# A change to a kernel

A Trainium2 kernel in Tile for eight cores. Each change is traced through the code before it is run; then its result is given, and at the end why.

## The inputs

From the reference program:

~~~python
D_MODEL = 2048
BATCH = 1
SEQ = 256
DEPTH = 1
GRID_W = 64
N_MEM = 256
HEAD_DIM = 128
NA_HEADS = 8
NA_WIN_ROWS = 8
NA_WIN_COLS = 16
SG_GROUPS = 4
SG_CHUNK = 128
MEM_HEADS = 4
D_NA = NA_HEADS * HEAD_DIM
D_SG = SG_GROUPS * HEAD_DIM
D_MEM = MEM_HEADS * HEAD_DIM
D_MIX = D_NA + D_SG + D_MEM
D_IN = 3 * D_NA + 2 * D_SG + D_MEM
D_FF = 5632
EPS = 1e-6
NEG_INF = -1e30
kernel_name = "hybrid_natten_gmlp_memxattn_macaron"
_drawn_inputs = setup_float32
def setup_float32(seed: int = 0) -> dict:
    key = jax.random.key(0)
    ks = jax.random.split(key, 32)
    L = DEPTH
    def nrm(k, shape, scale):
        return jax.random.normal(k, shape, jnp.float32) * scale
    def gain(k, shape):
        return 1.0 + 0.05 * jax.random.normal(k, shape, jnp.float32)
    return {
        "x": nrm(ks[0], (BATCH, SEQ, D_MODEL), 1.0),
        "mem": nrm(ks[1], (BATCH, N_MEM, D_MODEL), 1.0),
        "ffn1_norm_pre": gain(ks[2], (L, D_MODEL)),
        "ffn1_w_gate_up": nrm(ks[3], (L, D_MODEL, 2 * D_FF), D_MODEL ** -0.5),
        "ffn1_w_down": nrm(ks[4], (L, D_FF, D_MODEL), D_FF ** -0.5),
        "ffn1_norm_post": gain(ks[5], (L, D_MODEL)),
        "mix_norm_pre": gain(ks[6], (L, D_MODEL)),
        "mem_norm": gain(ks[7], (L, D_MODEL)),
        "w_in": nrm(ks[8], (L, D_MODEL, D_IN), D_MODEL ** -0.5),
        "w_mem_kv": nrm(ks[9], (L, D_MODEL, 2 * D_MEM), D_MODEL ** -0.5),
        "na_rpb": nrm(ks[10], (L, NA_HEADS, 2 * NA_WIN_ROWS - 1, 2 * NA_WIN_COLS - 1), 0.1),
        "sg_ln_gain": gain(ks[11], (L, SG_GROUPS, HEAD_DIM)),
        "sg_ln_bias": nrm(ks[12], (L, SG_GROUPS, HEAD_DIM), 0.02),
        "sg_w_spatial": nrm(ks[13], (L, SG_GROUPS, SG_CHUNK, SG_CHUNK), SG_CHUNK ** -0.5),
        "sg_b_spatial": nrm(ks[14], (L, SG_GROUPS, SG_CHUNK), 0.02),
        "out_norm_na": gain(ks[15], (L, D_NA)),
        "out_norm_sg": gain(ks[16], (L, D_SG)),
        "out_norm_mem": gain(ks[17], (L, D_MEM)),
        "w_out": nrm(ks[18], (L, D_MIX, D_MODEL), D_MIX ** -0.5),
        "mix_norm_post": gain(ks[19], (L, D_MODEL)),
        "ffn2_norm_pre": gain(ks[20], (L, D_MODEL)),
        "ffn2_w_gate_up": nrm(ks[21], (L, D_MODEL, 2 * D_FF), D_MODEL ** -0.5),
        "ffn2_w_down": nrm(ks[22], (L, D_FF, D_MODEL), D_FF ** -0.5),
        "ffn2_norm_post": gain(ks[23], (L, D_MODEL)),
        "final_norm": gain(ks[24], (L, D_MODEL)),
    }
def setup_float32(seed=0):
    import zlib
    import numpy as np
    out = dict(_drawn_inputs(seed))
    spreads = {}
    factors = {'sg_ln_gain': 3.228,
     'sg_ln_bias': 8.0,
     'sg_b_spatial': 8.0,
     'out_norm_sg': 3.215,
     'out_norm_mem': 3.365,
     'ffn2_norm_post': 3.634}
    for name, (base, spread) in spreads.items():
        noise = np.random.default_rng([zlib.crc32(name.encode()), seed]).standard_normal(out[name].shape)
        drawn = base * np.exp(spread * noise) if base else spread * noise
        out[name] = __import__('jax').numpy.asarray(drawn.astype(out[name].dtype))
    for name, factor in factors.items():
        out[name] = (out[name] * factor).astype(out[name].dtype)
    return out
def setup_inputs():
    return {k: jnp.asarray(v).astype(jnp.bfloat16) for k, v in setup_float32(0).items()}
~~~

## The kernel

This version passes the check below.

~~~python
from concourse import bass, mybir
from concourse.replica_groups import get_cc_xor_peer_info
BF = mybir.dt.bfloat16
F32 = mybir.dt.float32
A = mybir.AluOpType
AF = mybir.ActivationFunctionType
AX = mybir.AxisListType
ALL = [list(range(8))]
D = 2048
KT = 16
EPS = 1e-6
NEG = -1e30
SCALE = 128 ** -0.5
def input_shard_spec():
    return {"w_mem_kv": (None, None, ("core_a", "core_b", "hbm"))}
class K:
    def __init__(self, tc, ins, out):
        self.tc, self.nc, self.ins, self.out = tc, tc.nc, ins, out
    def consts(self):
        nc, cp = self.nc, self.cp
        self.ident = cp.tile([128, 128], BF, name="ident")
        nc.gpsimd.memset(self.ident[:], 0.0)
        nc.gpsimd.affine_select(out=self.ident[:], in_=self.ident[:], compare_op=A.not_equal, fill=1.0,
                                base=0, pattern=[[-1, 128]], channel_multiplier=1)
        self.flip = cp.tile([128, 128], BF, name="flip")
        nc.gpsimd.memset(self.flip[:], 0.0)
        for s in (63, 191):
            nc.gpsimd.affine_select(out=self.flip[:], in_=self.flip[:], compare_op=A.not_equal, fill=1.0,
                                    base=-s, pattern=[[1, 128]], channel_multiplier=1)
        nc.gpsimd.memset(self.flip[0:64, 64:128], 0.0)
        nc.gpsimd.memset(self.flip[64:128, 0:64], 0.0)
        self.bd = cp.tile([128, 16, 8], F32, name="bd")
        nc.gpsimd.memset(self.bd[:], 1.0 / D)
        nc.gpsimd.affine_select(out=self.bd[:], in_=self.bd[:], compare_op=A.is_ge, fill=0.0,
                                base=0, pattern=[[-8, 16], [0, 8]], channel_multiplier=1)
        nc.gpsimd.affine_select(out=self.bd[:], in_=self.bd[:], compare_op=A.is_ge, fill=0.0,
                                base=7, pattern=[[8, 16], [0, 8]], channel_multiplier=-1)
        self.mhalf = cp.tile([128, 16], F32, name="mhalf")
        nc.gpsimd.memset(self.mhalf[:], -0.5)
        self.bd16 = cp.tile([128, 16], F32, name="bd16")
        nc.gpsimd.tensor_scalar(out=self.bd16[:], in0=self.bd[:, :, 0], scalar1=D / 8.0, scalar2=None, op0=A.mult)
        self.ones128 = cp.tile([128, 128], F32, name="ones128")
        nc.gpsimd.memset(self.ones128[:], 1.0)
        self.ones = cp.tile([128, 1], BF, name="ones")
        nc.gpsimd.memset(self.ones[:], 1.0)
    def warm(self, n):
        ps = self.pacc.tile([128, 4, 128], F32, name="acc")
        for _ in range(n):
            self.nc.tensor.matmul(ps[:], self.ident[:], self.ident[:].unsqueeze(1).broadcast_to([128, 4, 128]), start=True, stop=True)
    def load(self, us, out, in_):
        self.loads.append((us, out, in_))
    def pull(self, us, after=None):
        while self.loads and us > 0:
            t, o, i = self.loads.pop(0)
            us -= t
            d = self.nc.sync.dma_start(out=o, in_=i)
            if after is not None:
                self.tc.add_manual_dep(d.ins, after.ins.name, mybir.DependencyInfo(
                    mybir.DependencyClass.Sync, mybir.DependencyReason.DATA), reason="load behind exchange")
                after = None
    def pull_all(self, tile, after=None):
        n = max([i + 1 for i, (_, o, _) in enumerate(self.loads) if o.tensor is tile[:].tensor], default=0)
        self.pull(sum(l[0] for l in self.loads[:n]) - 0.01 if n else 0, after)
    def load_x(self):
        nc, cp, q = self.nc, self.cp, self.nc.sync
        self.rows = cp.tile([16, 128], BF, name="rows")
        self.xin = [self.xp.tile([128, D], BF, name="xin") for _ in range(2)]
        for lo, n in ((0, 512), (512, 512), (1024, 1024)):
            q.dma_start(out=self.xin[0][:, lo:lo + n], in_=self.ins["x"][0, 0:128, lo:lo + n])
            if lo == 0:
                q.dma_start(out=self.rows[0:16, :], in_=self.ins["ffn1_norm_pre"][0].rearrange("(k f) -> k f", f=128))
    def load_x1(self):
        for j in range(2):
            self.nc.sync.dma_start(out=self.xin[1][:, j * 1024:(j + 1) * 1024], in_=self.ins["x"][0, 128:256, j * 1024:(j + 1) * 1024])
    def load_small1(self):
        nc, cp, ins, pid, grp = self.nc, self.cp, self.ins, self.pid, self.grp
        q = nc.sync
        self.rows2 = cp.tile([64, 128], BF, name="rows2")
        nc.gpsimd.memset(self.rows2[:], 0.0)
        self.memr = []
        for hf in range(2):
            t = cp.tile([128, 256], BF, name=f"memr{hf}")
            self.load(0.2, t[:], ins["mem"][0, bass.ds(pid * 16 + hf * 128, 16), :].rearrange("t (c f) -> t c f", f=256))
            self.memr.append(t)
        self.load_gain("mem_norm")
        self.load(0.1, self.rows2[32:33, :], ins["out_norm_na"][0:1, bass.ds(pid * 128, 128)])
        self.load(0.1, self.rows2[33:34, :], ins["out_norm_sg"][0:1, bass.ds(grp * 128, 128)])
        self.load(0.1, self.rows2[34:35, :], ins["out_norm_mem"][0:1, bass.ds(grp * 128, 128)])
        for p, n in ((35, "sg_ln_gain"), (36, "sg_ln_bias")):
            self.load(0.1, self.rows2[p:p + 1, :], ins[n][0, bass.ds(grp, 1), :])
        self.xres = []
        for hf in range(2):
            t = cp.tile([128, 256], BF, name=f"xres{hf}")
            self.load(0.1, t[:], ins["x"][0, bass.ds(pid * 16 + hf * 128, 16), :].rearrange("t (c f) -> t c f", f=256))
            self.xres.append(t)
        self.load_gain("ffn1_norm_post")
        self.load_gain("mix_norm_pre")
    def load_gain(self, n):
        t = self.cp.tile([128, 256], BF, name={"final_norm": "g_mem_norm", "ffn2_norm_pre": "memr0", "ffn2_norm_post": "memr1"}.get(n, "g_" + n))
        a = self.ins[n][0, 0:1]
        self.load(0.2, t[:], bass.AP(a.tensor, 0, [[0, 16], [256, 8], [1, 256]]))
        self.g[n] = t
    def load_small2(self):
        nc, cp, ins, pid, grp = self.nc, self.cp, self.ins, self.pid, self.grp
        self.bsb = cp.tile([128, 128], BF, name="bsb")
        self.wsr = cp.tile([128, 128], BF, name="wsr")
        for t, n in ((self.bsb, "sg_b_spatial"),):
            self.load(0.18, t[:], ins[n][0, bass.ds(grp, 1), :].broadcast_to([128, 128]))
        self.load(0.18, self.wsr[:], ins["sg_w_spatial"][0, bass.ds(grp, 1), :, :].rearrange("o p q -> (o p) q"))
        self.bmr = []
        a = ins["na_rpb"][0, bass.ds(pid, 1), 0:1, 0:1]
        for hf in range(2):
            t = cp.tile([128, 4, 64], BF, name=f"bmr{hf}")
            for rr in range(2):
                r = hf * 2 + rr
                src = bass.AP(a.tensor, a.offset + ((7 - r) * 31 - 48), [[1, 64], [31, 4], [1, 64]])
                self.load(0.18, t[rr * 64:(rr + 1) * 64], src)
            self.bmr.append(t)
    def col_gains(self, rows, name):
        nc = self.nc
        n = rows.shape[0]
        ps = self.ptp.tile([128, n], BF, name="tp")
        nc.tensor.transpose(ps[:], rows[:], self.ident[0:n, 0:n])
        t = self.cp.tile([128, n], F32, name=name)
        nc.vector.tensor_copy(t[:], ps[:])
        return t
    def prep_w(self):
        nc, cp = self.nc, self.cp
        ps = self.ptp.tile([128, 128], BF, name="tp")
        nc.tensor.transpose(ps[:], self.wsr[:], self.ident[:])
        self.wsT = cp.tile([128, 128], BF, name="wsT")
        nc.scalar.copy(self.wsT[:], ps[:])
        yield
        ps = self.ptp.tile([128, 128], F32, name="tp")
        nc.tensor.matmul(ps[:], self.onesb[:], self.wsT[:], start=True, stop=True)
        self.sbias = cp.tile([128, 128], F32, name="sbias")
        nc.vector.scalar_tensor_tensor(out=self.sbias[:], in0=ps[:], scalar=self.gcol2[:, 36:37], in1=self.bsb[:], op0=A.mult, op1=A.add)
        yield
    def col_mask(self):
        nc = self.nc
        self.cm = self.cp.tile([128, 64], BF, name="cm")
        nc.gpsimd.memset(self.cm[:], 0.0)
        for rr in range(2):
            v = self.cm[rr * 64:(rr + 1) * 64]
            nc.gpsimd.affine_select(out=v[:, 16:64], in_=v[:, 16:64], compare_op=A.is_gt, fill=NEG,
                                    base=8 - 16, pattern=[[-1, 48]], channel_multiplier=1)
            nc.gpsimd.affine_select(out=v[:, 0:48], in_=v[:, 0:48], compare_op=A.is_ge, fill=NEG,
                                    base=8, pattern=[[1, 48]], channel_multiplier=-1)
    def rsqrt(self, dst, src, n=1):
        self.nc.gpsimd.tensor_tensor(out=dst, in0=src, in1=self.mhalf[:, 0:n], op=A.pow)
    def transpose_x(self, hf, xT, gcol):
        nc = self.nc
        x = self.xin[hf]
        for k4 in range(4):
            ps = self.pacc.tile([128, 4, 128], BF, name="acc")
            for kk in range(4):
                k = k4 * 4 + kk
                nc.tensor.transpose(ps[:, kk, :], x[:, k * 128:(k + 1) * 128], self.ident[:])
            o = xT[:, k4 * 4:k4 * 4 + 4, hf * 128:(hf + 1) * 128]
            if k4 != 1:
                nc.vector.tensor_tensor(out=o, in0=ps[:], in1=gcol[:, k4 * 4:k4 * 4 + 4].unsqueeze(2).broadcast_to([128, 4, 128]), op=A.mult)
            else:
                for kk in range(4):
                    k = k4 * 4 + kk
                    nc.scalar.activation(o[:, kk, :], ps[:, kk, :], AF.Copy, scale=gcol[:, k:k + 1])
    def tok_r(self, x):
        nc = self.nc
        ss = self.sm.tile([128, 4], F32, name="nss", bufs=2)
        for i in range(2):
            j = self.bp.tile([128, 8, 128], BF, name="part", bufs=3)
            nc.scalar.activation(j[:].rearrange("p a b -> p (a b)"), x[:, i * 1024:(i + 1) * 1024], AF.Square, accum_out=ss[:, i:i + 1])
        nc.vector.tensor_tensor(out=ss[:, 2:3], in0=ss[:, 0:1], in1=ss[:, 1:2], op=A.add)
        nc.vector.tensor_scalar(out=ss[:, 1:2], in0=ss[:, 2:3], scalar1=1.0 / D, scalar2=EPS, op0=A.mult, op1=A.add)
        self.rsqrt(ss[:, 2:3], ss[:, 1:2])
        return ss[:, 2:3]
    def bcast_r(self, r, rbc):
        nc = self.nc
        dg = self.sm.tile([128, 128], F32, name="dg")
        nc.vector.tensor_scalar(out=dg[:], in0=self.ident[:], scalar1=r, scalar2=None, op0=A.mult)
        ps = self.ptp.tile([128, 128], F32, name="tp")
        nc.tensor.matmul(ps[:], self.ones128[:], dg[:], start=True, stop=True)
        nc.vector.tensor_copy(rbc, ps[:])
    def load_gu(self, wgu_d, first):
        nc, pid = self.nc, self.pid
        wgu = self.wp.tile([128, 16, 2, 704], BF, name="wgu")
        if first:
            v = wgu_d[0].rearrange("(k p) (h f) -> p k h f", p=128, h=2)
        else:
            v = wgu_d[0].rearrange("(c p i) (h f) -> p c i h f", p=128, i=2, h=2)
        for k in range(16):
            vk = v[:, k] if first else v[:, k // 2, k % 2]
            self.load(1.04, wgu[:, k], vk[:, :, bass.ds(pid * 704, 704)])
        return wgu
    def load_wd(self, wd_d, wd=None):
        nc, pid = self.nc, self.pid
        if wd is None:
            wd = self.wp.tile([128, 6, 2048], BF, name="wd")
            nc.gpsimd.memset(wd[0:64, 5, :], 0.0)
        for j in range(5):
            self.load(1.59, wd[:, j, :], wd_d[0, bass.ds(pid * 704 + 64 + j * 128, 128), :])
        self.load(0.8, wd[64:128, 5, :], wd_d[0, bass.ds(pid * 704, 64), :])
        return wd
    def gu(self, wgu, xk, rbc, hT, hf):
        nc = self.nc
        bank = [self.pacc.tile([128, 4, 128], F32, name="acc") for _ in range(3)]
        place = [(0, 0), (0, 1), (0, 2), (0, 3), (2, 0), (2, 1), (1, 0), (1, 1), (1, 2), (1, 3), (2, 2)]
        first, last = {0: 0, 1: 6, 2: 4}, {0: 3, 1: 9, 2: 10}
        wf = wgu[:].rearrange("p k h f -> p k (h f)")
        def mm(k, n):
            b, q = place[n]
            nc.tensor.matmul(bank[b][:, q, :], wf[:, k, n * 128:(n + 1) * 128], xk(k),
                             start=(k == 0 and first[b] == n), stop=(k == 15 and last[b] == n))
        for k in range(12):
            for n in range(11):
                mm(k, n)
            yield
        for b in (0, 2, 1):
            for k in range(12, 16):
                for n in range(11):
                    if place[n][0] == b:
                        mm(k, n)
            if b:
                yield
        tok = slice(hf * 128, hf * 128 + 128)
        t = self.sm.tile([128, 6, 128], F32, name="gt")
        t2 = self.sm.tile([128, 5, 128], F32, name="gt2")
        s = self.sm.tile([128, 6, 128], F32, name="gs")
        def scale(o, i, n):
            nc.vector.tensor_tensor(out=o, in0=i, in1=rbc.unsqueeze(1).broadcast_to([128, n, 128]), op=A.mult)
        scale(t[:, 0:4, :], bank[0][:], 4)
        scale(t[:, 4:6, :], bank[2][:, 0:2, :], 2)
        nc.scalar.activation(s[0:64, 0:5, :], t[64:128, 0:5, :], AF.Silu)
        nc.scalar.activation(s[64:128, 0:5, :], t[0:64, 1:6, :], AF.Silu)
        nc.scalar.activation(s[64:128, 5, :], t[0:64, 0, :], AF.Silu)
        scale(t2[:, 0:4, :], bank[1][:], 4)
        scale(t2[:, 4:5, :], bank[2][:, 2:3, :], 1)
        nc.vector.tensor_tensor(out=hT[:, 0:5, tok], in0=s[:, 0:5, :], in1=t2[:], op=A.mult)
        nc.vector.tensor_tensor(out=hT[64:128, 5, tok], in0=s[64:128, 5, :], in1=t[64:128, 5, :], op=A.mult)
    def down(self, wd, hT, hf, sems):
        nc, cc = self.nc, self.cc
        wv = wd[:].rearrange("p j (c i f) -> p j i c f", c=8, i=2)
        recv = self.recv[hf]
        for i in range(2):
            part = self.bp.tile([128, 8, 128], BF, name="part", bufs=3)
            for q, c0, n in ((0, 0, 4), (1, 4, 2), (1, 6, 2)):
                ps = self.pacc.tile([128, n * 128], F32, name="acc")
                for j in range(6):
                    nc.tensor.matmul(ps[:], hT[:, j, hf * 128:(hf + 1) * 128], wv[:, j, i, c0:c0 + n, :], start=(j == 0), stop=(j == 5))
                    if j == 2 and n == 4:
                        yield
                o = part[:, c0:c0 + n, :].rearrange("p c f -> p (c f)")
                if c0 < 6:
                    nc.scalar.copy(o, ps[:])
                else:
                    self.ev = nc.vector.tensor_copy(o, ps[:])
                if c0 == 6:
                    inc = cc.remote_dma_broadcast_einops(recv[:, :, i, :], part[:], remote_sem=sems[i],
                                                         rearrange="R (S p) c f -> S (p c) R f")
                    cc.wait_inc(sems[i], inc, acquire=[recv[:, :, i, :]])
                yield
    def row_r(self, cols, w, ps=None):
        nc = self.nc
        more = ps is not None
        if not more:
            ps = self.ptp.tile([128, 1], F32, name="tp")
        for n, c in enumerate(cols):
            nc.tensor.matmul(ps[:], self.bd[:].rearrange("p a b -> p (a b)"), c, start=(n == 0 and not more), stop=(n == len(cols) - 1))
        t = self.sm.tile([128, 2], F32, name="rr", bufs=4)
        nc.vector.tensor_scalar(out=t[:, 0:1], in0=ps[:], scalar1=w ** -2, scalar2=EPS * w ** -2, op0=A.mult, op1=A.add)
        self.rsqrt(t[:, 1:2], t[:, 0:1])
        return t[:, 1:2]
    def pre_res(self, hres, gnext):
        t = self.cp.tile([128, 256], F32, name="hresg", bufs=2)
        self.nc.gpsimd.tensor_tensor(out=t[:], in0=hres[:], in1=gnext[:], op=A.mult)
        return t
    def mean_parts(self, fg, hres, sl, ss, c):
        nc = self.nc
        j = self.sm.tile([128, 256], F32, name="s", bufs=2)
        nc.vector.tensor_tensor_reduce(out=j[:, sl], in0=fg[:, sl], in1=hres[:, sl], scale=2.0, scalar=0.0,
                                       op0=A.mult, op1=A.add, accum_out=ss[:, c + 1:c + 2])
        j = self.sm.tile([128, 256], BF, name="junkd", bufs=2)
        nc.scalar.activation(j[:, sl], fg[:, sl], AF.Square, accum_out=ss[:, c:c + 1])
    def chain(self, src, gpost, gnext, hres, hresg, w, sems, dst, rdst, keep, final):
        nc, cc = self.nc, self.cc
        ss = self.sm.tile([128, 8], F32, name="css", bufs=2)
        fg = self.sm.tile([128, 256], F32, name="fg", bufs=2)
        fgp = self.sm.tile([128, 256], F32, name="fgp", bufs=2)
        kind, f = src
        junk = self.sm.tile([128, 256], BF, name="junkc", bufs=2)
        bd = self.bd[:].rearrange("p a b -> p (a b)")
        psr = None
        split = final and keep == 1
        for i in range(2 if kind == "sum" else 1):
            if kind == "sum":
                sl = slice(i * 128, i * 128 + 128)
                ps = self.pacc.tile([128, 128], F32, name="acc")
                for r in range(8):
                    nc.tensor.matmul(ps[:], self.ident[:], f[:, r, i, :], start=(r == 0), stop=(r == 7))
                if i:
                    psr = self.ptp.tile([128, 1], F32, name="tp")
                    nc.tensor.matmul(psr[:], bd, ss[:, 0:1], start=True, stop=False)
                fi = ps[:]
            else:
                sl, fi = slice(0, 256), f[:]
            nc.scalar.activation(junk[:, sl], fi, AF.Square, accum_out=ss[:, i:i + 1])
            nc.vector.tensor_tensor(out=fg[:, sl], in0=fi, in1=gpost[:, sl], op=A.mult)
            last = ss[:, i:i + 1]
            if split:
                self.mean_parts(fg, hres, slice(i * 128, i * 128 + 128), ss, 2 + 2 * i)
                if i == 0:
                    nc.vector.tensor_tensor(out=fgp[:, sl], in0=fg[:, sl], in1=gnext[:, sl], op=A.mult)
            yield
        r = self.row_r([last], w, psr)
        if final and not split:
            self.mean_parts(fg, hres, slice(0, 256), ss, 2)
        sl = slice(128 if split else 0, 256)
        nc.vector.tensor_tensor(out=fgp[:, sl], in0=fg[:, sl], in1=gnext[:, sl], op=A.mult)
        if final:
            yield
            ps = self.ptp.tile([128, 2], F32, name="tp")
            for c in (2, 4)[:1 + split]:
                nc.tensor.matmul(ps[:], bd, ss[:, c:c + 2], start=(c == 2), stop=(c == 2 + 2 * split))
            m = self.sm.tile([128, 8], F32, name="mh", bufs=2)
            yield
            nc.vector.scalar_tensor_tensor(out=m[:, 3:4], in0=ps[:, 1:2], scalar=r, in1=self.hsq[:, keep:keep + 1], op0=A.mult, op1=A.add)
            nc.vector.tensor_tensor(out=m[:, 2:3], in0=r, in1=r, op=A.mult)
            nc.vector.scalar_tensor_tensor(out=m[:, 4:5], in0=ps[:, 0:1], scalar=m[:, 2:3], in1=m[:, 3:4], op0=A.mult, op1=A.add)
            nc.vector.tensor_scalar(out=m[:, 5:6], in0=m[:, 4:5], scalar1=0.0, scalar2=EPS, op0=A.max, op1=A.add)
            self.rsqrt(m[:, 6:7], m[:, 5:6])
            hg = self.sm.tile([128, 256], F32, name="s", bufs=2)
            nc.vector.scalar_tensor_tensor(out=hg[:], in0=fgp[:], scalar=r, in1=hresg[:], op0=A.mult, op1=A.add)
            yield
            o = self.bp.tile([128, 256], BF, name="fin", bufs=2)
            nc.vector.tensor_scalar(out=o[:], in0=hg[:], scalar1=m[:, 6:7], scalar2=None, op0=A.mult)
            w = 128 // len(sems)
            for n, sem in enumerate(sems):
                p = slice(w * n, w * n + w)
                inc = cc.remote_dma_broadcast_einops(dst[p], o[p], remote_sem=sem, repeat="R p f -> S p R f")
                cc.wait_inc(sem, inc, acquire=[dst[p]])
            yield
            return
        yield
        h = self.cp.tile([128, 256], F32, name=keep, bufs=2)
        hg = self.sm.tile([128, 256], BF, name="hg", bufs=2)
        nc.vector.scalar_tensor_tensor(out=hg[:], in0=fgp[:], scalar=r, in1=hresg[:], op0=A.mult, op1=A.add)
        junk = self.sm.tile([128, 256], BF, name="junkc", bufs=2)
        yield
        snd = self.bp.tile([128, 16, 8, 2], BF, name="snd", bufs=2)
        self.transpose_send(hg, snd)
        inc = cc.remote_dma_broadcast_einops(dst[:], snd[:].rearrange("p t c i -> p (t c i)"), remote_sem=sems[0],
                                             repeat="R p f -> S p R f")
        cc.wait_inc(sems[0], inc, acquire=[dst[:]])
        yield
        nc.vector.scalar_tensor_tensor(out=h[:], in0=fg[:], scalar=r, in1=hres[:], op0=A.mult, op1=A.add)
        nc.scalar.activation(junk[:], h[:], AF.Square, accum_out=ss[:, 2:3])
        yield
        r2 = self.row_r([ss[:, 2:3]], 1.0)
        m16 = self.sm.tile([128, 16], F32, name="m16", bufs=2)
        nc.vector.tensor_scalar(out=m16[:], in0=self.bd16[:], scalar1=r2, scalar2=None, op0=A.mult)
        yield
        ps = self.ptp.tile([128, 16], F32, name="tp")
        nc.tensor.matmul(ps[:], self.ones128[:], m16[:], start=True, stop=True)
        r16 = self.bp.tile([128, 16], F32, name="r16", bufs=2)
        self.ev = nc.vector.tensor_copy(r16[:], ps[:])
        inc = cc.remote_dma_broadcast_einops(rdst, r16[:], remote_sem=sems[1], repeat="R p f -> S p R f")
        cc.wait_inc(sems[1], inc, acquire=[rdst])
        self.hout = h
        yield
    def load_mixer(self):
        nc, half, grp = self.nc, self.half, self.grp
        w = self.ins["w_in"][0].rearrange("(c p i) f -> p c i f", p=128, i=2)
        self.win = self.wp.tile([128, 3, 8, 256], BF, name="win")
        self.wgrp = self.wp.tile([128, 3, 8, 128], BF, name="wgrp")
        for t, n, offs in ((self.win, 256, (0, 1024, 2048)), (self.wgrp, 128, (3584, 3072, 4096))):
            for s, off in enumerate(offs):
                v = t[:, s].rearrange("p (c i) f -> p i c f", i=2)
                for i in range(2):
                    self.load(0.73, v[:, i], w[:, bass.ds(half * 4, 4), i, bass.ds(grp * n + off, n)])
    def load_wkv(self):
        wk = self.ins["w_mem_kv"][0].rearrange("(c p i) f -> p c (i f)", p=128, i=2)
        self.wkv = self.wp.tile([128, 16, 128], BF, name="wkv")
        for c in range(0, 8, 4):
            self.load(0.75, self.wkv[:, 2 * c:2 * c + 8].rearrange("p (c i) f -> p c (i f)", i=2), wk[:, c:c + 4])
    def load_wout(self):
        nc, pid = self.nc, self.pid
        w = self.ins["w_out"][0].rearrange("(k p) f -> p k f", p=128)
        self.wout = self.wp.tile([128, 16, 256], BF, name="wout")
        for k in range(0, 16, 4):
            self.load(0.79, self.wout[:, k:k + 4], w[:, k:k + 4, bass.ds(pid * 256, 256)])
    def mem_gather(self, hf, sem):
        nc, cc = self.nc, self.cc
        x = self.memr[hf]
        ss = self.sm.tile([128, 1], F32, name="mss", bufs=2)
        junk = self.sm.tile([128, 256], BF, name="junkc", bufs=2)
        nc.scalar.activation(junk[:], x[:], AF.Square, accum_out=ss[:])
        yield
        r = self.row_r([ss[:]], 1.0)
        xn = self.sm.tile([128, 256], BF, name="hg", bufs=2)
        nc.vector.scalar_tensor_tensor(out=xn[:], in0=x[:], scalar=r, in1=self.g["mem_norm"][:], op0=A.mult, op1=A.mult)
        yield
        snd = self.bp.tile([128, 16, 8, 2], BF, name="snd", bufs=2)
        self.transpose_send(xn, snd)
        dst = self.memg[hf]
        inc = cc.remote_dma_broadcast_einops(dst, snd[:].rearrange("p t c i -> p (t c i)"), remote_sem=sem,
                                             repeat="R p f -> S p R f")
        cc.wait_inc(sem, inc, acquire=[dst])
        yield
    def transpose_send(self, hg, snd):
        nc = self.nc
        for i in range(2):
            ps = self.ptp.tile([128, 16, 8], BF, name="tp")
            nc.tensor.transpose(ps[:].rearrange("p t c -> p (t c)"), hg[:].rearrange("p (f i) -> p i f", i=2)[:, i, :], self.ident[:])
            self.evt = (nc.vector.tensor_copy if i and self.split_copy else nc.scalar.copy)(snd[:, :, :, i], ps[:])
    def mem_kv(self, sem):
        nc, cc = self.nc, self.cc
        ps = self.pacc.tile([128, 2, 128], F32, name="acc")
        mk = [m.rearrange("p r (t k) -> p k (r t)", k=16) for m in self.memg]
        for hf in range(2):
            for k in range(16):
                nc.tensor.matmul(ps[:, hf, :], self.wkv[:, k, :], mk[hf][:, k, :], start=(k == 0), stop=(k == 15))
                if k % 8 == 7:
                    yield
        kv = self.bp.tile([128, 256], BF, name="fin", bufs=2)
        self.ev = nc.scalar.copy(kv[:], ps[:].rearrange("p a b -> p (a b)"))
        inc = cc.remote_dma_broadcast_einops(self.kvall[:], kv[:], remote_sem=sem, repeat="R p f -> S p R f")
        cc.wait_inc(sem, inc, acquire=[self.kvall[:]])
        yield
    def mem_v(self):
        nc = self.nc
        self.kmT = self.cp.tile([128, 256], BF, name="kmT")
        vT = self.sm.tile([128, 256], BF, name="vT")
        self.vm = self.cp.tile([128, 2, 128], BF, name="vm")
        nc.scalar.copy(self.kmT[:], self.kvall[:, bass.ds(self.grp, 1), :].rearrange("p o f -> p (o f)"))
        nc.scalar.copy(vT[:], self.kvall[:, bass.ds(self.grp + 4, 1), :].rearrange("p o f -> p (o f)"))
        yield
        ps = self.ptp.tile([128, 2, 128], BF, name="tp")
        for m in range(2):
            nc.tensor.transpose(ps[:, m, :], vT[:, m * 128:(m + 1) * 128], self.ident[:])
        nc.scalar.copy(self.vm[:], ps[:])
        yield
    def to_peer(self, n, dst, src):
        for arm in self.tc.SwitchCoreId([mybir.EngineType.Pool], n=128):
            peer = get_cc_xor_peer_info(arm.logical, 1)
            self.cc.remote_dma(dst, src(1 - arm.logical % 2), remote_sem=self.sem_p[n], pid=peer.peer_pid,
                               routing_id=peer.peer_routing_id, dma_engine_mask=0xFFFF)
        self.cc.wait_inc(self.sem_p[n], 16, acquire=[dst])
    def half_rows(self, hf):
        self.nc.vector.tensor_copy(self.xs[:, hf], self.xn1[:, hf].rearrange("p r (t k) -> p (r t) k", k=16)[:, :, bass.ds(self.half * 8, 8)])
    def factor(self, hf):
        j = self.sm.tile([128, 128], F32, name="dg")
        self.nc.vector.tensor_tensor_reduce(out=j[:], in0=self.rn1[:, hf].rearrange("p r t -> p (r t)"), in1=self.ident[:], scale=1.0,
                                            scalar=0.0, op0=A.mult, op1=A.add, accum_out=self.rc[:, hf:hf + 1])
    def proj_group(self, hf, parts):
        nc, xk = self.nc, self.xs[:, hf].rearrange("p t k -> p k t")
        if 0 in parts:
            self.psg = self.pacc.tile([128, 3, 128], F32, name="acc")
        for s in parts:
            for k in range(8):
                a, b = self.wgrp[:, s, k, :], xk[:, k, :]
                if s == 0:
                    a, b = b, a
                nc.tensor.matmul(self.psg[:, s, :], a, b, start=(k == 0), stop=(k == 7))
    def group_out(self, hf):
        nc, ps, x = self.nc, self.psg, self.gsnd
        rb = self.rn1[:, hf].rearrange("p r t -> p (r t)")
        nc.vector.tensor_scalar(out=x[:, hf, 0, :], in0=ps[:, 0, :], scalar1=self.rc[:, hf:hf + 1], scalar2=None, op0=A.mult)
        nc.vector.tensor_tensor(out=x[:, hf, 1, :], in0=ps[:, 1, :], in1=rb, op=A.mult)
        self.ev = nc.vector.scalar_tensor_tensor(out=x[:, hf, 2, :], in0=ps[:, 2, :], scalar=SCALE, in1=rb, op0=A.mult, op1=A.mult)
    def proj_qk(self, hf, s):
        nc, xk = self.nc, self.xs[:, hf].rearrange("p t k -> p k t")
        ps = self.psqk[hf, s] = self.pacc.tile([128, 2, 128], F32, name="acc")
        for h in range(2):
            for k in range(8):
                nc.tensor.matmul(ps[:, h, :], self.win[:, s, k, h * 128:h * 128 + 128], xk[:, k, :], start=(k == 0), stop=(k == 7))
    def qk_out(self, hf, s):
        rb = self.rn1[:, hf].rearrange("p r t -> p (r t)")
        self.ev = self.nc.vector.scalar_tensor_tensor(out=self.qksnd[:, :, s, hf, :], in0=self.psqk[hf, s][:], scalar=(SCALE, 1.0)[s],
                                                      in1=rb.unsqueeze(1).broadcast_to([128, 2, 128]), op0=A.mult, op1=A.mult)
    def proj_values(self, hf):
        nc, xk = self.nc, self.xs[:, hf].rearrange("p t k -> p k t")
        ps = self.pacc.tile([128, 256], F32, name="acc")
        for k in range(8):
            nc.tensor.matmul(ps[:], xk[:, k, :], self.win[:, 2, k, :], start=(k == 0), stop=(k == 7))
        self.ev = nc.scalar.activation(self.vsnd[:, :, hf, :], ps[:].rearrange("p (h f) -> p h f", h=2), AF.Copy, scale=self.rc[:, hf:hf + 1])
    def sum_qk(self):
        mine = self.qksnd[:, bass.ds(self.half, 1)].rearrange("p o s n t -> p (o s n t)")
        self.nc.vector.tensor_tensor(out=self.qkv[:, 0:2].rearrange("p s n t -> p (s n t)"), in0=mine,
                                     in1=self.qkrecv[:].rearrange("p s n t -> p (s n t)"), op=A.add)
    def sum_values(self):
        mine = self.vsnd[:, bass.ds(self.half, 1)].rearrange("p o n t -> p (o n t)")
        self.nc.vector.tensor_tensor(out=self.vh[:].rearrange("p n t -> p (n t)"), in0=mine, in1=self.vrecv[:].rearrange("p n t -> p (n t)"), op=A.add)
    def sum_group(self):
        nc = self.nc
        self.gs = self.sm.tile([128, 6, 128], F32, name="gs")
        self.uv = self.gs[:, 4:6].rearrange("p a b -> p (a b)")
        self.qm = self.sm.tile([128, 128], BF, name="qm")
        mine = self.gsnd[:, bass.ds(self.half, 1)].rearrange("p o s t -> p (o s) t")
        nc.vector.tensor_tensor(out=self.gs[:, 4:6], in0=mine[:, 0:2], in1=self.grecv[:, 0:2], op=A.add)
        nc.vector.tensor_tensor(out=self.qm[:], in0=mine[:, 2], in1=self.grecv[:, 2], op=A.add)
    def attn(self, slot):
        nc = self.nc
        ps = self.pacc.tile([128, 256], F32, name="acc")
        if slot < 2:
            nc.tensor.matmul(ps[:], self.flip[:], self.bmr[slot][:].rearrange("p a b -> p (a b)"), start=True, stop=False)
            nc.tensor.matmul(ps[:].rearrange("p (a b) -> p a b", b=64), self.ident[:], self.cm[:].unsqueeze(1).broadcast_to([128, 4, 64]),
                             start=False, stop=False)
            yield
            nc.tensor.matmul(ps[:], self.qkv[:, 0, slot, :], self.qkv[:, 1].rearrange("p a b -> p (a b)"), start=False, stop=True)
            v, gcol = self.vh[:], 32
        else:
            nc.tensor.matmul(ps[:], self.qm[:], self.kmT[:], start=True, stop=True)
            v, gcol = self.vm[:], 34
        st = self.sm.tile([128, 4], F32, name="st", bufs=2)
        nc.vector.tensor_reduce(out=st[:, 0:1], in_=ps[:], axis=AX.X, op=A.max, negate=True)
        p = self.sm.tile([128, 256], BF, name="p", bufs=2)
        nc.scalar.activation(p[:], ps[:], AF.Exp, bias=st[:, 0:1], scale=1.0, accum_out=st[:, 1:2])
        yield
        nc.vector.reciprocal(st[:, 2:3], st[:, 1:2])
        pn = self.sm.tile([128, 256], BF, name="pn", bufs=2)
        nc.vector.tensor_scalar(out=pn[:], in0=p[:], scalar1=st[:, 2:3], scalar2=None, op0=A.mult)
        yield
        pst = self.ptp.tile([128, 2, 128], BF, name="tp")
        for m in range(2):
            nc.tensor.transpose(pst[:, m, :], pn[:, m * 128:(m + 1) * 128], self.ident[:])
        pT = self.sm.tile([128, 2, 128], BF, name="pT", bufs=2)
        nc.vector.tensor_copy(pT[:], pst[:])
        yield
        ps = self.pacc.tile([128, 128], F32, name="acc")
        for m in range(2):
            nc.tensor.matmul(ps[:], v[:, m, :], pT[:, m, :], start=(m == 0), stop=(m == 1))
        yield from self.emit_y(ps[:], gcol, slot)
    def emit_y(self, yT, gcol, slot):
        nc, cc = self.nc, self.cc
        if slot == 2:
            self.evy = nc.vector.tensor_scalar(out=self.ysend[:, slot, :], in0=yT, scalar1=self.gcol2[:, gcol:gcol + 1], scalar2=None, op0=A.mult)
        else:
            self.evy = nc.scalar.activation(self.ysend[:, slot, :], yT, AF.Copy, scale=self.gcol2[:, gcol:gcol + 1])
        if slot != 2:
            self.send_y(slot)
        yield
        sq = self.sm.tile([128, 128], BF, name="sq", bufs=4)
        if slot == 2:
            nc.vector.tensor_tensor(out=sq[:], in0=yT, in1=yT, op=A.mult)
        else:
            nc.scalar.activation(sq[:], yT, AF.Square)
        yield
        ps = self.ptp.tile([128, 1], F32, name="tp")
        nc.tensor.matmul(ps[:], sq[:], self.ones[:], start=True, stop=True)
        c = slot
        self.evs = nc.vector.tensor_scalar(out=self.sst[:, c:c + 1], in0=ps[:], scalar1=0.5 if c < 2 else 1.0, scalar2=None, op0=A.mult)
        yield
    def send_y(self, slot):
        cc, sem = self.cc, self.sem_y[slot]
        inc = cc.remote_dma_broadcast_einops(self.yall[:, :, slot, :], self.ysend[:, slot, :], remote_sem=sem,
                                             repeat="R p f -> S p R f")
        cc.wait_inc(sem, inc, acquire=[self.yall[:, :, slot, :]])
    def gelu2(self, o, x, t, eng):
        nc = self.nc
        c0 = (2 / 3.141592653589793) ** 0.5
        a, b, c, th = [t[:, n, :] for n in range(4)]
        nc.scalar.activation(a, x, AF.Square)
        yield
        eng.tensor_scalar(out=b, in0=a, scalar1=c0 * 0.044715, scalar2=c0, op0=A.mult, op1=A.add)
        eng.tensor_tensor(out=c, in0=b, in1=x, op=A.mult)
        nc.scalar.activation(th, c, AF.Tanh)
        yield
        nc.vector.scalar_tensor_tensor(out=o, in0=th, scalar=1.0, in1=x, op0=A.add, op1=A.mult)
    def spatial_v(self):
        nc = self.nc
        y2 = self.gs[:, 2, :]
        yield from self.gelu2(y2, self.uv[:, 0:128], self.sm.tile([128, 6, 128], F32, name="gt"), nc.vector)
        yield
        bs = self.sm.tile([128, 6], F32, name="bs")
        nc.vector.bn_stats(bs[:], y2)
        mv = self.sm.tile([128, 4], F32, name="mv")
        nc.vector.bn_aggr(mv[:, 0:2], bs[:])
        nc.vector.tensor_scalar(out=mv[:, 2:3], in0=mv[:, 1:2], scalar1=4 * EPS, scalar2=None, op0=A.add)
        self.rsqrt(mv[:, 3:4], mv[:, 2:3])
        yield
        self.vn = self.sm.tile([128, 128], BF, name="vn")
        nc.vector.tensor_scalar(out=self.vn[:], in0=y2, scalar1=mv[:, 0:1], scalar2=mv[:, 3:4], op0=A.subtract, op1=A.mult)
        yield
    def spatial_u(self):
        yield from self.gelu2(self.gs[:, 3, :], self.uv[:, 128:256], self.sm.tile([128, 5, 128], F32, name="gt2"), self.nc.gpsimd)
        yield
    def spatial(self):
        nc = self.nc
        psm = self.pacc.tile([128, 128], F32, name="acc")
        nc.tensor.matmul(psm[:], self.vn[:], self.wsT[:], start=True, stop=True)
        mx = self.sm.tile([128, 128], F32, name="v1")
        nc.vector.scalar_tensor_tensor(out=mx[:], in0=psm[:], scalar=self.gcol2[:, 35:36], in1=self.sbias[:], op0=A.mult, op1=A.add)
        yield
        ysg = self.sm.tile([128, 128], F32, name="v2")
        nc.vector.scalar_tensor_tensor(out=ysg[:], in0=mx[:], scalar=0.5, in1=self.gs[:, 3, :], op0=A.mult, op1=A.mult)
        yield from self.emit_y(ysg[:], 33, 2)
    def send_ss(self):
        nc, cc = self.nc, self.cc
        dst = self.ssall
        inc = cc.remote_dma_broadcast_einops(dst[:], self.sst[:], remote_sem=self.sem_ss[0], repeat="R p f -> S p R f")
        cc.wait_inc(self.sem_ss[0], inc, acquire=[dst[:]])
    def branch_r(self):
        nc = self.nc
        t = self.sm.tile([128, 2, 3], F32, name="br0")
        nc.vector.tensor_reduce(out=t[:, :, 0], in_=self.ssall[:, :, 0:2].rearrange("p r s -> p s r"), axis=AX.X, op=A.add)
        nc.vector.tensor_reduce(out=t[:, :, 1:3], in_=self.ssall[:, :, 2:4].rearrange("p (g n) b -> p n b g", n=2), axis=AX.X, op=A.add)
        u = self.sm.tile([128, 2, 3], F32, name="br1")
        nc.vector.tensor_scalar(out=u[:], in0=t[:], scalar1=1.0 / 512, scalar2=EPS, op0=A.mult, op1=A.add)
        r = self.sm.tile([128, 2, 3], F32, name="brr0")
        for hf in range(2):
            self.rsqrt(r[:, hf], u[:, hf], 3)
        return r
    def out_mm(self, hf, slot):
        nc = self.nc
        ps = self.pacc.tile([128, 256], F32, name="acc")
        if slot == 0:
            for h in range(8):
                nc.tensor.matmul(ps[:], self.yall[:, h, hf, :], self.wout[:, h, :], start=(h == 0), stop=(h == 7))
        else:
            for g in range(4):
                nc.tensor.matmul(ps[:], self.yall[:, 2 * g + hf, slot, :], self.wout[:, 4 * slot + g, :], start=(g == 0), stop=(g == 3))
        return ps
    def out_send(self, hf, t1, ps, r, sem):
        nc, cc = self.nc, self.cc
        o = self.bp.tile([128, 256], BF, name="fin", bufs=2)
        self.ev = nc.vector.scalar_tensor_tensor(out=o[:], in0=ps[:], scalar=r, in1=t1[:], op0=A.mult, op1=A.add)
        dst = self.orecv[hf]
        inc = cc.remote_dma_broadcast_einops(dst[:], o[:], remote_sem=sem, rearrange="R (S p) f -> S (p R) f")
        cc.wait_inc(sem, inc, acquire=[dst[:]])
    def store(self, hf, pieces):
        v = self.out[0, hf * 128:hf * 128 + 128, :].rearrange("(r t) (c f) -> (t c) r f", r=8, c=8)
        w = 128 // pieces
        for n in range(pieces):
            p = slice(w * n, w * n + w)
            self.nc.sync.dma_start(out=v[p], in_=self.gat[hf][p])
    def run(self):
        nc, tc, ins, cc = self.nc, self.tc, self.ins, self.cc
        pid = nc.partition_id()
        self.pid = pid
        self.grp = pid // 2
        self.half = pid % 2
        with tc.manual_schedule():
            self.body()
    def body(self):
        nc, tc, ins, cc = self.nc, self.tc, self.ins, self.cc
        s = iter(cc.sems)
        sem_d = [[next(s), next(s)] for _ in range(4)]
        sem_c = [[next(s), next(s)] for _ in range(6)]
        self.sem_y = [next(s) for _ in range(4)]
        self.sem_ss = [next(s) for _ in range(2)]
        sem_o = [next(s), next(s)]
        sem_m = [next(s) for _ in range(3)]
        self.sem_p = [next(s) for _ in range(3)]
        sem_f = [sem_c[4][:1], [*sem_c[5], sem_c[4][1], next(s)]]
        self.loads, self.g = [], {}
        self.split_copy = True
        nc.scalar.preload_act_table_set("silu_and_others")
        self.load_x()
        self.consts()
        wgu1 = self.load_gu(ins["ffn1_w_gate_up"], True)
        big, self.loads = self.loads, []
        self.load_small1()
        small, late, self.loads = self.loads[:-4], self.loads[-4:], []
        for n, l in enumerate(big):
            self.loads.append(l)
            if n >= 2 and small:
                self.loads.append(small.pop(0))
        wd1 = self.load_wd(ins["ffn1_w_down"])
        self.loads += late
        self.load_x1()
        self.pull(99)
        self.warm(3)
        gcol = self.col_gains(self.rows, "gcol")
        xT = self.bp.tile([128, 16, 256], BF, name="xT")
        self.transpose_x(0, xT, gcol)
        rx = self.cp.tile([128, 2, 128], F32, name="rx")
        hT = self.bp.tile([128, 6, 256], BF, name="hT")
        nc.gpsimd.memset(hT[0:64, 5, :], 0.0)
        ga = self.gu(wgu1, lambda k: xT[:, k, 0:128], rx[:, 0], hT, 0)
        gb = self.gu(wgu1, lambda k: xT[:, k, 128:256], rx[:, 1], hT, 1)
        self.col_mask()
        self.onesb = self.cp.tile([128, 128], BF, name="onesb")
        nc.gpsimd.memset(self.onesb[:], 1.0)
        self.transpose_x(1, xT, gcol)
        rr = [self.tok_r(self.xin[hf]) for hf in range(2)]
        mg = [self.mem_gather(hf, sem_m[hf]) for hf in range(2)]
        for k in range(12):
            take(ga, 1)
            take(gb, 1)
            if k in (5, 6):
                self.bcast_r(rr[k - 5], rx[:, k - 5])
            if k in (5, 6, 7, 8):
                take(mg[(k - 5) % 2], 1)
            if k > 9:
                take(mg[k - 10])
        self.load_wkv()
        self.load_mixer()
        big, self.loads = self.loads, []
        self.load_small2()
        for n in ("mix_norm_post", "ffn2_norm_pre"):
            self.load_gain(n)
        small, self.loads = self.loads, []
        for n, l in enumerate(big):
            self.loads.append(l)
            if small:
                self.loads.append(small.pop(0))
        self.load_wout()
        self.pull(1.3, self.evt)
        take(ga)
        take(gb)
        wgu2 = self.load_gu(ins["ffn2_w_gate_up"], False)
        late, self.loads = self.loads[-8:], self.loads[:-8]
        for n in ("ffn2_norm_post", "final_norm"):
            self.load_gain(n)
        self.loads += late
        hres = self.xres
        hresg = [self.pre_res(hres[hf], self.g["mix_norm_pre"]) for hf in range(2)]
        def ch1(hf):
            return self.chain(("sum", self.recv[hf]), self.g["ffn1_norm_post"], self.g["mix_norm_pre"], hres[hf], hresg[hf], 0.5,
                              sem_c[hf], self.xn1[:, hf], self.rn1[:, hf], "h1", False)
        da, db, ca, cb = self.down(wd1, hT, 0, sem_d[0]), self.down(wd1, hT, 1, sem_d[1]), ch1(0), ch1(1)
        self.qkv = self.cp.tile([128, 2, 2, 128], BF, name="qkv")
        self.vh = self.cp.tile([128, 2, 128], BF, name="vh")
        self.ysend = self.bp.tile([128, 4, 128], BF, name="ysend")
        self.sst = self.bp.tile([128, 4], F32, name="sst")
        self.gcol2 = self.col_gains(self.rows2, "gcol2")
        take(da, 2)
        nc.scalar.preload_act_table_set("exp_and_others")
        take(da, 2)
        self.pull(1.9, self.ev)
        take(da)
        self.pull(1.9, self.ev)
        take(db, 4)
        self.pull_all(self.wsr)
        pw = self.prep_w()
        take(pw, 1)
        self.pull(2.6, self.ev)
        take(ca, 2)
        take(db, 2)
        take(ca, 1)
        take(db, 1)
        take(ca, 1)
        take(pw)
        take(db)
        take(ca, 2)
        self.pull(2.0, self.evt)
        mk = self.mem_kv(sem_m[2])
        self.xs = self.xp.tile([128, D], BF, name="xin")[:].rearrange("p (h t k) -> p h t k", h=2, k=8)
        self.qksnd = self.bp.tile([128, 2, 2, 2, 128], BF, name="qksnd")
        self.vsnd = self.bp.tile([128, 2, 2, 128], BF, name="vsnd")
        self.psqk = {}
        self.gsnd = self.bp.tile([128, 2, 3, 128], BF, name="gsnd")
        na0, na1, mm, sv, sp = self.attn(0), self.attn(1), self.attn(3), self.spatial_v(), self.spatial()
        self.rc = self.sm.tile([128, 2], F32, name="rc2")
        take(cb, 1)
        take(mk, 2)
        take(ca, 1)
        take(cb, 1)
        take(mk, 1)
        take(cb, 1)
        take(ca)
        h1a = self.hout
        self.half_rows(0)
        take(mk, 1)
        take(cb, 1)
        self.proj_group(0, (0,))
        take(cb, 2)
        self.proj_group(0, (1, 2))
        take(mk)
        take(cb, 1)
        self.proj_qk(0, 0)
        self.half_rows(1)
        take(cb)
        h1b = self.hout
        hs = [h1a, h1b]
        self.pull(1.5, self.ev)
        self.factor(0)
        self.group_out(0)
        self.proj_group(1, (0, 1, 2))
        mv = self.mem_v()
        take(mv, 1)
        self.qk_out(0, 0)
        self.proj_qk(0, 1)
        self.factor(1)
        self.group_out(1)
        self.to_peer(0, self.grecv[:], lambda o: self.gsnd[:, o])
        self.pull_all(self.wout, self.ev)
        self.proj_qk(1, 0)
        self.qk_out(0, 1)
        take(mv)
        self.sum_group()
        take(sv, 1)
        take(mm, 1)
        self.proj_qk(1, 1)
        self.qk_out(1, 0)
        take(sv, 1)
        take(na0, 1)
        take(na1, 1)
        self.qk_out(1, 1)
        self.to_peer(1, self.qkrecv[:], lambda o: self.qksnd[:, o])
        su = self.spatial_u()
        take(su, 2)
        self.pull(1.0, self.ev)
        take(mm, 1)
        self.proj_values(0)
        take(sv, 2)
        self.sum_qk()
        take(mm, 1)
        take(sv)
        self.proj_values(1)
        self.to_peer(2, self.vrecv[:], lambda o: self.vsnd[:, o])
        hresg = [self.pre_res(hs[hf], self.g["ffn2_norm_pre"]) for hf in range(2)]
        take(mm, 1)
        take(na0, 1)
        take(na1, 1)
        take(mm, 1)
        take(su)
        take(sp, 1)
        self.warm(2)
        take(na0, 1)
        take(na1, 1)
        self.sum_values()
        self.warm(2)
        take(na0, 1)
        take(na1, 1)
        take(na0, 1)
        take(na1, 1)
        take(sp, 2)
        self.load_wd(ins["ffn2_w_down"], wd1)
        ps3 = [self.out_mm(hf, 3) for hf in range(2)]
        take(mm)
        take(na0, 1)
        take(na1, 1)
        take(sp)
        take(na0)
        take(na1)
        self.send_ss()
        self.send_y(2)
        self.pull(1.9, self.evs)
        ps0 = [self.out_mm(hf, 0) for hf in range(2)]
        br = self.branch_r()
        for hf in range(2):
            ps2 = self.out_mm(hf, 2)
            t0 = self.sm.tile([128, 256], F32, name="s", bufs=2)
            nc.scalar.activation(t0[:], ps0[hf][:], AF.Copy, scale=br[:, hf, 0:1])
            t = self.sm.tile([128, 256], F32, name="fg", bufs=2)
            nc.vector.scalar_tensor_tensor(out=t[:], in0=ps3[hf][:], scalar=br[:, hf, 2:3], in1=t0[:], op0=A.mult, op1=A.add)
            self.out_send(hf, t, ps2, br[:, hf, 1:2], sem_o[hf])
            self.pull(0.9, self.ev)
        self.warm(3)
        def ch2(hf):
            return self.chain(("sb", self.orecv[hf]), self.g["mix_norm_post"], self.g["ffn2_norm_pre"], hs[hf], hresg[hf], 1.0,
                              sem_c[2 + hf], self.xn2[hf], self.rn2[:, hf], "h2", False)
        ca, cb = ch2(0), ch2(1)
        xk = [x[:].rearrange("p r (t k) -> p k (r t)", k=16) for x in self.xn2]
        ga, gb = [self.gu(wgu2, lambda k, hf=hf: xk[hf][:, k, :], self.rn2[:, hf].rearrange("p r t -> p (r t)"), hT, hf) for hf in range(2)]
        self.split_copy = False
        take(ca, 2)
        self.warm(5)
        take(ca, 1)
        take(cb, 1)
        take(ca, 1)
        self.warm(2)
        take(cb, 1)
        take(cb, 2)
        take(ca, 1)
        take(cb, 1)
        nc.scalar.preload_act_table_set("silu_and_others")
        self.warm(1)
        self.pull(2.2, self.evt)
        take(ga, 2)
        take(ca, 1)
        take(cb, 1)
        take(ga, 2)
        take(ca)
        h2a = self.hout
        take(cb)
        h2 = [h2a, self.hout]
        self.pull(99, self.ev)
        take(ga, 1)
        hresg = [self.pre_res(h2[hf], self.g["final_norm"]) for hf in range(2)]
        q = self.sm.tile([128, 2], F32, name="hsq1")
        for hf in range(2):
            junk = self.sm.tile([128, 256], BF, name="junkc", bufs=2)
            nc.scalar.activation(junk[:], h2[hf][:], AF.Square, accum_out=q[:, hf:hf + 1])
        for k in range(12):
            take(gb, 1)
            if k < 7:
                take(ga, 1)
            if k == 4:
                ps = self.ptp.tile([128, 2], F32, name="tp")
                nc.tensor.matmul(ps[:], self.bd[:].rearrange("p a b -> p (a b)"), q[:], start=True, stop=True)
                self.hsq = self.sm.tile([128, 2], F32, name="hsq2")
                nc.vector.tensor_copy(self.hsq[:], ps[:])
        take(ga)
        take(gb)
        def ch3(hf):
            return self.chain(("sum", self.recv[hf]), self.g["ffn2_norm_post"], self.g["final_norm"], h2[hf], hresg[hf], 0.5,
                              sem_f[hf], self.gat[hf], None, hf, True)
        take(self.down(wd1, hT, 0, sem_d[2]))
        db, ca, cb = self.down(wd1, hT, 1, sem_d[3]), ch3(0), ch3(1)
        take(db, 2)
        take(ca, 1)
        take(db, 1)
        take(ca, 1)
        take(db, 1)
        take(ca, 1)
        take(db, 2)
        take(ca, 2)
        take(db)
        take(ca)
        self.store(0, 1)
        take(cb, 1)
        take(cb)
        self.store(1, 4)
def take(gen, n=10 ** 9):
    for _ in range(n):
        if next(gen, gen) is gen:
            return
def kernel(tc, ins, outs):
    k = K(tc, ins, outs[0])
    with tc.sbuf_pool(name="cp", bufs=1) as k.cp, tc.sbuf_pool(name="wp", bufs=1) as k.wp, \
            tc.sbuf_pool(name="xp", bufs=2) as k.xp, tc.sbuf_pool(name="bp", bufs=1) as k.bp, \
            tc.sbuf_pool(name="sm", bufs=1) as k.sm, tc.sbuf_pool(name="rp", bufs=1) as rp, \
            tc.psum_pool(name="pacc", bufs=6) as k.pacc, tc.psum_pool(name="ptp", bufs=2) as k.ptp:
        k.recv = [rp.tile([128, 8, 2, 128], BF, name=f"recv{i}") for i in range(2)]
        k.xn1 = rp.tile([128, 2, 8, 256], BF, name="xn1")
        k.xn2 = [k.xn1[:, 0], k.xn1[:, 1]]
        k.rn1 = rp.tile([128, 2, 8, 16], F32, name="rn1")
        k.rn2 = rp.tile([128, 2, 8, 16], F32, name="rn2")
        k.yall = rp.tile([128, 8, 4, 128], BF, name="yall")
        k.ssall = rp.tile([128, 8, 4], F32, name="ssall")
        k.orecv = [rp.tile([128, 256], BF, name=f"orecv{i}") for i in range(2)]
        k.kvall = rp.tile([128, 8, 256], BF, name="kvall")
        yf = k.yall[:].rearrange("p r s f -> p (r s f)")
        k.gat = [yf[:, i * 2048:(i + 1) * 2048].rearrange("p (r f) -> p r f", r=8) for i in range(2)]
        k.memg = k.gat
        k.qkrecv = rp.tile([128, 2, 2, 128], BF, name="qkrecv")
        k.vrecv = rp.tile([128, 2, 128], BF, name="vrecv")
        k.grecv = rp.tile([128, 3, 128], BF, name="grecv")
        outs_ = [t[:] for t in (*k.recv, k.xn1, k.rn1, k.rn2, k.yall, k.kvall, k.ssall, *k.orecv, k.qkrecv, k.vrecv, k.grecv)]
        with tc.collective(replica_groups=ALL, shared_outs=outs_, sems=36) as k.cc:
            k.run()
~~~

## The check

Each version is built for the chip and then run in the instruction-level simulator with its race detector on. The run must end, and the outputs must be finite and agree with the reference within bounds. A version can fail by a data race, a semaphore race, a deadlock, NaN or inf, wrong values, a read of memory that it has not written, or a refusal by the build. The simulator fills memory that was never written with NaN and refuses most reads of bytes that still belong to an earlier tile. Tile gives a tile its slot at its first write; tiles of one tag take their slots in the order in which the code first writes them, while other ready work may be reordered; a deadlock over slots is found when the kernel is built. The race detector takes semaphore waits and drains, with what follows from them, as order. Queue order serves between TensorE's matmuls and transposes, except in the row-tile case below; on another engine it does not order a compute instruction's write after an earlier compute instruction's read, whatever the distance. It also counts as data races, when nothing orders them, two engines on one PSUM bank and 32-partition quadrant, reads included; two matmuls from different row tiles of one tiling mode into one bank and quadrant; and two Pool instructions in which different Q7 cores both read or both write the same 16 partitions, the cores being counted from each operand's start partition. A wait on an engine's compute instruction covers its earlier compute instructions. Most reads of SBUF or PSUM bytes last written under another tensor's name are refused, padding included.

## Change 1, to the kernel above

~~~diff
--- before.py
+++ after.py
@@ -733,7 +733,7 @@
         self.pull_all(self.wsr)
         pw = self.prep_w()
         take(pw, 1)
-        self.pull(2.6, self.ev)
+        self.pull(2.5, self.ev)
         take(ca, 2)
         take(db, 2)
         take(ca, 1)
~~~

### Trace

1. The single hunk changes the budget of one `pull` from 2.6 to 2.5. It touches the list `self.loads`, the sync-queue DMAs that this and later pulls issue, and the weight tiles `wout`, `wgu` and the gain tiles. No shape, tag, bank or semaphore is edited.

2. `pull` runs `while self.loads and us > 0`, pops a load and subtracts its cost. Only the number popped matters, so the queue contents at this call are needed.

3. `self.pull(99)` empties the first batch: 16×1.04 + 5×1.59 + 0.8 plus small loads is below 99. Then `big` holds wkv 2×0.75, win 3×2×0.73 and wgrp 3×2×0.73, which is 14 loads. `small` holds bsb 0.18, wsr 0.18, four bmr loads at 0.18 and two gains at 0.2, which is 8 loads.

4. Interleaved order, with W for the mixer loads:
kv0 .75, bsb .18, kv1 .75, wsr .18, W0 .73, bmr .18, W1, bmr, W2, bmr, W3, bmr, W4, mix_norm_post .2, W5, ffn2_norm_pre .2, W6 to W11, wout 4×.79. Later appended: wgu2 k=0..7 at 1.04, two gains at .2, wgu2 k=8..15.

5. `pull(1.3, self.evt)`: kv0 leaves .55, bsb .37, kv1 −.38. Three popped.

6. First `pull(1.9)`: wsr 1.72, W0 .99, bmr .81, W1 .08, bmr −.10. Stop.

7. Second `pull(1.9)`: W2 1.17, bmr .99, W3 .26, bmr .08, W4 −.65. Stop.

8. `pull_all(self.wsr)`: wsr left the list in step 6, so `n` is 0 and the budget is 0. Nothing popped.

9. The changed call. With 2.6: mix_norm_post 2.4, W5 1.67, ffn2_norm_pre 1.47, W6 .74, W7 .01, still above zero, so W8 is popped, −.72. With 2.5: 2.3, 1.57, 1.37, W6 .64, W7 −.09. Stop. W8 now stays in the list. The margins .01 and .09 are far above float rounding.

10. The first popped load, which carries the manual dependency on `self.ev`, is mix_norm_post in both versions, so that edge is the same instruction.

11. Next is `self.pull(2.0, self.evt)`. Before: W9 1.27, W10 .54, W11 −.19, so all mixer weights were issued. After: W8 1.27, W9 .54, W10 −.19. W11 stays in the list.

12. What is W11? The loop runs win (W0 to W5), then wgrp with offsets (3584, 3072, 4096): s=0 is W6, W7; s=1 is W8, W9; s=2 is W10, W11. W11 has i=1 and destination `v[:, 1]` with `v = t[:, s].rearrange("p (c i) f -> p i c f", i=2)`, that is `wgrp[:, 2, k, :]` for k = 1, 3, 5, 7.

13. When is W11 issued? The following pull is `self.pull(1.5, self.ev)`, after `hs = [h1a, h1b]`. It pops W11 (.77 left) and wout0 (−.02). Before, it popped wout0 (.71) and wout1.

14. Is `wgrp[:, 2]` read before that? `self.proj_group(0, (0,))` reads s=0, loaded in step 9. `self.proj_group(0, (1, 2))` comes next, ahead of `pull(1.5)` in program order. For s=1 it reads W8 and W9, both issued in step 11. For s=2 it runs `a, b = self.wgrp[:, s, k, :], xk[:, k, :]` for k = 0..7: k=0 is W10's data, k=1 is W11's, whose DMA is not yet traced.

15. Does another writer cover those bytes? `wgrp` is allocated once in `load_mixer` in pool `wp` under its own name, with no memset. W10 writes only even k. The matmul at s=2, k=1 therefore has no earlier writer; the later DMA W11 is traced as a write after that read, and it also depends on `self.ev`, produced downstream. The stationary operand is read from bytes never written under `wgrp`.

16. Consequence if the read were let through: NaN fill enters `psg[:, 2, :]`, then `gsnd[:, 0, 2]` in `group_out(0)`, `qm` on cores with half 0 and the memory attention. The unwritten read comes first.

17. Remaining pulls: `pull_all(self.wout, self.ev)` now sums three wout loads, 2.37 − .01, and pops all three before `out_mm`. The list after it is identical to the old one, so wgu2, the gains and `load_wd` keep their positions. `proj_group(1, (0, 1, 2))` follows `pull(1.5)` and reads a loaded W11.

18. Weighing: one fault, on every core and every schedule, since it is fixed by trace order: `proj_group(0, (1, 2))` reads `wgrp[:, 2, 1, :]` before W11 is issued. The check lists a read of unwritten memory as its own failure and it precedes any NaN in the output. The forecast is a failure by a read of unwritten memory, with NaN as the second possibility.

Verdict before the run: it reads memory that it has not written, or goes out of bounds (chance of passing: 2 in 100).

### Result

The version read memory that it had not written, or went out of bounds.

~~~text
concourse.bass_interp.WorkerFailure: Worker process crashed during simulation: 1 (exit code 1), 2 (exit code 1), 3 (exit code 1), 4 (exit code 1), 5 (exit code 1), 6 (exit code 1), 7 (exit code 1), 8 (exit code 1)
Worker 1 raised RuntimeError: Attempt to read data for sbuf tensor wgrp_644 (id: 65) accessed memory that's uninitialized
(The other workers' errors are in this exception's `raised`, and on stderr.)
~~~

## Trying a fix

Step 15 found it: the message's `wgrp_644` is `wgrp`, whose slice [:, 2, 1, :] is W11's, read in `proj_group(0, (1, 2))`. The budget 2.5 set it off. The next pull must carry four 0.73 loads, so its budget must exceed 2.19.

~~~diff
--- before.py
+++ after.py
@@ -743,5 +743,5 @@
         take(db)
         take(ca, 2)
-        self.pull(2.0, self.evt)
+        self.pull(2.3, self.evt)
         mk = self.mem_kv(sem_m[2])
         self.xs = self.xp.tile([128, D], BF, name="xin")[:].rearrange("p (h t k) -> p h t k", h=2, k=8)
~~~

From 2.3 the pull leaves 1.57, 0.84, 0.11 and −0.62, so W8 to W11 are all issued before the group projections read them. The list then starts at wout0 as in the passing kernel, so later pulls are unchanged. W8 alone moves behind `self.evt`; that copy needs no mixer weight, so no cycle arises. No space or semaphore count changes, and a second hidden fault is unlikely. Chance of passing: 96 in 100.

The patched version passed the check.

The run confirms that W11, issued ahead of the group projections, removes the refused read; the patched version was not run on a chip. The patch cures the fault. It keeps the 2.5 budget and gives up none of the change: W8 still goes out one pull later than in the kernel above. The try's "must carry four 0.73 loads" is too strong, because an added pull ahead of `self.proj_group(0, (1, 2))` could issue W11 instead.

## Why change 1 failed

The rule comes from the code: `pull` pops loads `while self.loads and us > 0`, and a load has no DMA until it is popped. A leftover of .01 protected the kernel above, since it let one more load go.

A chip would be harmed too (not run): by the code, four of the eight matmuls at s=2 for hf=0 would take stale SBUF bytes as weights, and `qm` on cores with half 0 would be wrong.

The trace in hindsight. Step 1 lists the wrong tiles: the loads that shift fill `wgrp` and `wout`, while the `wgu` and gain loads keep their pulls, as steps 9 and 17 show. Steps 9 and 11 decided it, and steps 12 to 15 tied the late load to its read. The result settles the doubt of step 18: the run stops at the uninitialized read of `wgrp`, before any NaN is reported. The NaN path of step 16 was not reached. The pass of the patched version agrees with steps 9 to 15.

To carry over. When a budget of a queue-draining helper such as `pull` changes, replay the queue through that call and the later ones, until the list is again what it was at the same point before the change. Check that each shifted load is still issued before the first instruction that reads its slice.
